# A change to a kernel

A Trainium2 kernel in raw Bass. Each change is traced through the code before it is run; then its result is given, and at the end why.

## The inputs

From the reference program:

~~~python
D_MODEL = 1024
BATCH = 1
SEQ = 1024
DEPTH = 1
HEAD_DIM = 128
ATTN_GROUPS = ((128, 1), (512, 4), (2048, 16))
N_GROUPS = 3
HEADS_PER_GROUP = 4
ATTN_QKV_W = N_GROUPS * HEADS_PER_GROUP * HEAD_DIM
ATTN_OUT = HEADS_PER_GROUP * HEAD_DIM
CONV_CH = 512
CONV_WIDTH = 31
N_MEM = 256
N_XHEADS = 4
XATTN_W = N_XHEADS * HEAD_DIM
N_BRANCH = 3
D_FF = 2816
FFN_CONV_WIDTH = 3
N_BUCKETS = 32
MAX_DISTANCE = 2048
N_REL_HEADS = N_GROUPS * HEADS_PER_GROUP
RMS_EPS = 1e-6
LN_EPS = 1e-5
N_IN = 3 * ATTN_QKV_W + 2 * CONV_CH + XATTN_W + N_BRANCH * D_MODEL
IN_SPLITS = (ATTN_QKV_W, 2 * ATTN_QKV_W, 3 * ATTN_QKV_W,
             3 * ATTN_QKV_W + CONV_CH, 3 * ATTN_QKV_W + 2 * CONV_CH,
             3 * ATTN_QKV_W + 2 * CONV_CH + XATTN_W)
kernel_name = "hybrid_gated_dilated_conformer_block"
_drawn_inputs = setup_inputs
def setup_inputs(seed: int = 0) -> dict:
    key = jax.random.key(seed)
    ks = iter(jax.random.split(key, 32))
    nrm = lambda shape, scale: scale * jax.random.normal(next(ks), shape, jnp.float32)
    L = DEPTH
    return {
        "x": nrm((BATCH, SEQ, D_MODEL), 1.0),
        "mem": nrm((BATCH, N_MEM, D_MODEL), 1.0),
        "rel_bias_table": nrm((N_BUCKETS, N_REL_HEADS), 0.2),
        "attn_norm_w": 1.0 + nrm((L, D_MODEL), 0.02),
        "w_in": nrm((L, D_MODEL, N_IN), D_MODEL ** -0.5),
        "b_gate": nrm((L, N_BRANCH * D_MODEL), 0.02),
        "q_norm_w": 1.0 + nrm((L, N_GROUPS, HEAD_DIM), 0.02),
        "k_norm_w": 1.0 + nrm((L, N_GROUPS, HEAD_DIM), 0.02),
        "w_attn_o": nrm((L, ATTN_OUT, D_MODEL), ATTN_OUT ** -0.5),
        "conv_dw_w": nrm((L, CONV_WIDTH, CONV_CH), CONV_WIDTH ** -0.5),
        "conv_dw_b": nrm((L, CONV_CH), 0.02),
        "conv_ln_w": 1.0 + nrm((L, CONV_CH), 0.02),
        "conv_ln_b": nrm((L, CONV_CH), 0.02),
        "w_conv_o": nrm((L, CONV_CH, D_MODEL), CONV_CH ** -0.5),
        "mem_norm_w": 1.0 + nrm((L, D_MODEL), 0.02),
        "w_mem_kv": nrm((L, D_MODEL, 2 * XATTN_W), D_MODEL ** -0.5),
        "xq_norm_w": 1.0 + nrm((L, HEAD_DIM), 0.02),
        "xk_norm_w": 1.0 + nrm((L, HEAD_DIM), 0.02),
        "w_cross_o": nrm((L, XATTN_W, D_MODEL), XATTN_W ** -0.5),
        "w_out": nrm((L, D_MODEL, D_MODEL), D_MODEL ** -0.5),
        "ffn_norm_w": 1.0 + nrm((L, D_MODEL), 0.02),
        "w_up": nrm((L, D_MODEL, 2 * D_FF), D_MODEL ** -0.5),
        "ffn_conv_w": nrm((L, FFN_CONV_WIDTH, 2 * D_FF), FFN_CONV_WIDTH ** -0.5),
        "ffn_conv_b": nrm((L, 2 * D_FF), 0.02),
        "w_down": nrm((L, D_FF, D_MODEL), D_FF ** -0.5),
    }
def setup_inputs(seed=0):
    import zlib
    import numpy as np
    out = dict(_drawn_inputs(seed))
    spreads = {}
    factors = {'rel_bias_table': 4.21,
     'attn_norm_w': 6.904,
     'b_gate': 8.0,
     'q_norm_w': 8.0,
     'k_norm_w': 8.0,
     'conv_dw_b': 22.068,
     'conv_ln_w': 33.485,
     'conv_ln_b': 35.491,
     'mem_norm_w': 8.0,
     'xq_norm_w': 8.0,
     'xk_norm_w': 8.0,
     'ffn_norm_w': 15.25,
     'ffn_conv_b': 15.006}
    for name, (base, spread) in spreads.items():
        noise = np.random.default_rng([zlib.crc32(name.encode()), seed]).standard_normal(out[name].shape)
        drawn = base * np.exp(spread * noise) if base else spread * noise
        out[name] = __import__('jax').numpy.asarray(drawn.astype(out[name].dtype))
    for name, factor in factors.items():
        out[name] = (out[name] * factor).astype(out[name].dtype)
    return out
~~~

## The kernel

This version passes the check below. Parts that the changes do not touch are left out, as marked.

~~~python
import math
from contextlib import ExitStack
import numpy as np
import concourse.bass as bass
from concourse import mybir
F32 = mybir.dt.float32
F32R = mybir.dt.float32r
ALU = mybir.AluOpType
ACT = mybir.ActivationFunctionType
AX = mybir.AxisListType
P = 128
S = 1024
D = 1024
NT = S // P
KT = D // P
CW = 512
HD = 128
NH = 4
NG = 3
# ... lines 20 to 23 left out
CONV_CH = 512
FT = CONV_CH // P
N_MEM = 256
MT = N_MEM // P
# ... lines 28 to 60 left out
SLOTS_BRANCH = 3 * RING
BASE_BRANCH = BASE_CROSS + RING
# ... lines 63 to 85 left out
def build(nc, x, mem, rel_bias_table, attn_norm_w, w_in, b_gate, q_norm_w, k_norm_w, w_attn_o, conv_dw_w,
# ... lines 87 to 93 left out
    with ctx:
        bottom = (nc.sbuf_base + 63) // 64 * 64
        def at(name, offset, shape, dt=F32):
            return nc.alloc_sbuf_tensor_at(name, [P] + shape, dt, offset=bottom + offset)
# ... lines 98 to 119 left out
        FREE = (STATS + 536 + 511) // 512 * 512
        psum = ctx.enter_context(nc.psum_tensor("psum", [P, 8, CW], F32))
        def banks(b, n=2):
            return psum[:, b:b + n, :].rearrange("p b c -> p (b c)")
# ... lines 124 to 126 left out
        def sem(name):
            return ctx.enter_context(nc.semaphore(name))
# ... lines 129 to 147 left out
        def splits_act(act, turn, first=0, end=RING):
            for pos in range(first, end):
                split_hi(act, turn, pos)
        def splits_dve(dve, turn, first=0, end=RING):
# ... lines 152 to 175 left out
        def three(pe, dst, lhs, rhs, first, last):
            nc.tensor.matmul(dst, lhs[1], rhs[0], start=first, stop=False, skip_group_check=True)
            nc.tensor.matmul(dst, lhs[0], rhs[1], start=False, stop=False, skip_group_check=True)
            return nc.tensor.matmul(dst, lhs[0], rhs[0], start=False, stop=last, skip_group_check=True)
        gemm_done = sem("gemm_done")
        gemm_freed = sem("gemm_freed")
        def token_gemm(pe, index, turn, lhs, first, last, between=None):
            if index >= 2:
                pe.wait_ge(gemm_freed, index - 1)
            for k in range(KT):
                if first:
                    wait_slot(pe, turn, k)
                mm = three(pe, psum[:, index % 2, :], lhs(k), (whi[:, k, :], wlo[:, k, :]), k == 0, k == KT - 1)
# ... lines 189 to 194 left out
        def wait_gemm(eng, index):
            if index < 2 * MT:
                chunk, last = index // MT, index % MT == MT - 1
            else:
                chunk, last = 2 + (index - 2 * MT) // NT, (index - 2 * MT) % NT == NT - 1
# ... lines 200 to 256 left out
        def rows_pe_bank(pe, r, b, k):
# ... lines 258 to 262 left out
            for i in range(r.batch):
                mm = nc.tensor.transpose(psum[:, r.bank(b, k), i * P:(i + 1) * P],
# ... lines 265 to 272 left out
        def rows_act_hi(act, r, b, which=range(KT)):
            for n, w, src, hi, _ in rows_parts(r, b, which):
                act.wait_ge(row_tr, n + 1)
                nc.scalar.activation(hi, src, ACT.Copy, scale=w).then_inc(row_hi, 1)
        def rows_dve_lo(dve, r, b, which=range(KT)):
# ... lines 278 to 340 left out
        hn_lo = sem("hn_lo")
        s_done = sem("s_done")
        s_read = sem("s_read")
# ... lines 344 to 350 left out
        o_done = sem("o_done")
        o_read = sem("o_read")
        o_stored = [sem("o_stored_even"), sem("o_stored_odd")]
# ... lines 354 to 358 left out
        b_hi = sem("b_hi")
# ... lines 360 to 365 left out
        def norm_dve_sum(dve, n, sq):
            dve.wait_ge(hn_sq, n + 1)
            nc.vector.tensor_reduce(sumsq[:, 0:NH], sq[:].rearrange("p (h d) -> p h d", h=NH), AX.X,
                                    ALU.add).then_inc(hn_ss, 1)
        def norm_pool(pool, n):
            pool.wait_ge(hn_ss, n + 1)
            nc.gpsimd.tensor_scalar(meansq[:, 0:NH], sumsq[:, 0:NH], 1.0 / HD, RMS_EPS, ALU.mult,
                                    ALU.add).then_inc(hn_ms, 1)
# ... lines 374 to 384 left out
        def norm_pe(pe, n, index, qn):
            pe.wait_ge(gemm_freed, index + 1)
            if n >= 1:
                pe.wait_ge(hn_lo, n)
# ... lines 389 to 397 left out
        def norm_dve_lo(dve, n, wcol, hi, lo):
            dve.wait_ge(hn_hi, n + 1)
            nc.vector.scalar_tensor_tensor(lo, bank2_heads, vecs[:, wcol:wcol + 1], hi.bitcast(F32), ALU.mult,
                                           ALU.subtract).then_inc(hn_lo, 1)
        def values_hi(act, n, index, hi):
            wait_gemm(act, index)
            nc.scalar.copy(hi, psum[:, index % 2, :]).then_inc(v_hi_done, 1)
# ... lines 405 to 411 left out
        def memory_stage():
            def sync(sp):
                sp.dma_start(mem_rows[:], mem.rearrange("(t p) d -> p t d", p=P)).then_inc(mem_loaded, 16)
                sp.dma_start(ident[:], identity).then_inc(ident_loaded, 16)
                for src, dst in param_loads:
                    sp.dma_start(dst, src).then_inc(params_loaded, 16)
                load_turns(sp, 0, 1)
                for src, dst in bias_param_loads:
                    sp.dma_start(dst, src).then_inc(bias_params_loaded, 16)
                for b in range(2):
                    half = slice(b * NT // 2, (b + 1) * NT // 2)
# ... lines 423 to 426 left out
                sp.wait_ge(lines_copied, NG)
# ... lines 428 to 490 left out
            def tensor(pe):
# ... lines 492 to 525 left out
                        rows_pe_bank(pe, xr, 0, (k + 4) % KT)
                token_gemm(pe, MT, 1, mem_tiles[0], True, False, lambda k: between_values(0, k))
                bias_line(1)
                token_gemm(pe, MT + 1, 1, mem_tiles[1], False, True, lambda k: between_values(1, k))
# ... lines 530 to 538 stand in the diff
        sq = at("sq", off, [CW])
        qn = at("qn", off + 2048, [CW])
        qT = [at("q_hi", off + 4096, [NH, P], F32R), at("q_lo", off + 6144, [NH, P], F32R)]
        sc = at("sc", off + 8192, [NH, 2 * P])
        hankel = at("hankel", off + 8192, [NH, 2 * P])
        pt = [at("pt_hi", off + 12288, [2 * NH * P], F32R), at("pt_lo", off + 16384, [2 * NH * P], F32R)]
# ... lines 545 to 551 stand in the diff
        x_sq = at("x_sq", X_ROWS, [CW])
        x_qn = at("x_qn", X_ROWS + 2048, [CW])
        glu_sig = at("glu_sig", FREE, [FT, S])
        W_HALF = NU // 2
        w_sums = nc.dram_tensor("w_sums", (W_HALF, 4, P, CW), F32).ap()
# ... lines 557 to 559 left out
        for turn in range(BASE_ATT // RING, BASE_ATT // RING + 3 * NG):
# ... lines 561 to 575 left out
        def w_sums_dve(dve, n, which):
# ... lines 577 to 580 left out
            for j in which:
                if j:
                    dve.wait_ge(t_sum, 4 * n + j)
                dst, a, b = ((b11, b12, b11), (b12, b22, b12), (b22, b22, b11), (b21, b21, b22))[j]
                nc.vector.tensor_tensor(dst, a, b, ALU.subtract).then_inc(t_sum, 1)
        class Tile:
            def __init__(self, kind, g, t, i):
                self.kind, self.g, self.t = kind, g, t
                self.index = 2 * MT + i
                self.turn = BASE_CROSS // RING if kind == "X" else BASE_ATT // RING + i // NT
                self.n = MT + 2 * NT * g + (NT if kind == "Q" else 0) + t
                self.v = MT + NT * g + t
                self.a = NT * g + t
                self.prev = kind == "Q" and (t > 0 if g == 0 else t % 2 == 1 if g == 1 else False)
                self.width = 2 * P if self.prev or kind == "X" else P
# ... lines 596 to 601 stand in the diff
        for g in range(NG):
            for kind in "KVQ":
# ... lines 604 to 609 stand in the diff
        GROUP_TILES = range(0, N_TILES - NT)
        CROSS_TILES = range(N_TILES - NT, N_TILES)
        def tile_of(part, i, kinds):
            return tiles[i] if i in part and tiles[i].kind in kinds else None
        def rows_of(tl):
            g, t = tl.g, tl.t
            if g == 0:
                return group_out[g][t * P:(t + 1) * P, :]
            if g == 1:
# ... lines 619 to 627 stand in the diff
        sig_done = sem("sig_done")
        val_done = sem("val_done")
        prod_done = sem("prod_done")
        sum_done = sem("sum_done")
        def feature_half(pe, bank, slots, acts, f, half, first, last, done, between=None):
            for k, s in enumerate(slots):
                turn, pos = s // RING, s % RING
                if first:
                    wait_slot(pe, turn, pos)
                mm = three(pe, psum[:, bank + half, :],
                           (whi[:, pos, f * P:(f + 1) * P], wlo[:, pos, f * P:(f + 1) * P]),
                           (acts[0][:, k, half * CW:(half + 1) * CW], acts[1][:, k, half * CW:(half + 1) * CW]),
                           k == 0, k == len(slots) - 1)
                if last:
                    mm.then_inc(w_freed, 1)
                elif half == 1 and k == len(slots) - 1:
                    mm.then_inc(done, 1)
# ... lines 645 to 656 left out
        def gate_features(pe, before, slots, step=None, start=0):
# ... lines 658 to 665 left out
        def value_features(pe, before, slots, acts):
            for f in range(4):
                n = before + f
                if n >= 2:
                    pe.wait_ge(prod_done, n - 1)
# ... lines 671 to 694 left out
        def conv_step(dve, n):
            f, tap = conv_list[n]
            w, total, src = conv_weight(f, tap), conv_sum[f], u[:, f, tap:tap + S]
            if tap < CONV_W - 1 and (f, tap + 1) in conv_list:
                dve.wait_ge(conv_done, conv_list.index((f, tap + 1)) + 1)
            if tap == CONV_W - 1:
                dve.wait_ge(pad_set, 1)
                dve.wait_ge(prod_done, f + 1)
# ... lines 703 to 715 left out
        def tiles_pe(pe, part, filler):
            first, end = part[0], part[-1] + 1
            for i in range(first, end + 4):
                if i < end:
# ... lines 720 to 722 left out
                    if tl.kind == "X" and tl.t == 0:
                        pe.wait_ge(sig_done, FT - 1)
# ... lines 725 to 728 left out
                    token_gemm(pe, tl.index, tl.turn, tl.lhs, tl.t == 0, tl.last, between)
                    if tl.kind == "V" and tl.t == 0:
                        pe.wait_ge(bias_loaded, 16 * (tl.g + 1))
                        if tl.g >= 1:
                            pe.wait_ge(s_read, NT * tl.g)
                        for j in range(2):
                            mm = nc.tensor.matmul(psum[:, 3 + j, :], mirror_sb[:],
                                                  hankel[:, 2 * j:2 * j + 2, :].rearrange("p h c -> p (h c)"),
                                                  start=True, stop=True)
                        mm.then_inc(bias_flipped, 1)
                else:
# ... lines 740 to 745 stand in the diff
                tl = tile_of(part, i - 1, "KQX")
# ... lines 747 to 752 stand in the diff
                    pe.wait_ge(hn_lo, tl.n + 1)
                    if tl.kind == "Q":
                        if tl.a >= 1:
                            pe.wait_ge(s_read, tl.a)
                        if tl.t == 0:
                            pe.wait_ge(bias_ready, tl.g + 1)
                        c0 = (tl.t - tl.prev) * P
                        keys = [k[:, :, c0:c0 + tl.width] for k in kT]
                    else:
                        if tl.t == 0:
                            pe.wait_ge(s_read, tl.a)
                            pe.wait_ge(kv_loaded, 16 * 4)
                            pe.wait_ge(prod_done, FT)
                        else:
# ... lines 767 to 774 stand in the diff
                    if tl.kind == "Q":
                        pe.wait_ge(p_done, tl.a + 1)
                    else:
# ... lines 778 to 780 left out
                    for h in range(NH):
                        for kt in range(tl.width // P):
                            c = (h * tl.width // P + kt) * P
                            tr = nc.tensor.transpose(banks(5)[:, c:c + P], tl.sc[:, h, kt * P:(kt + 1) * P], ident[:])
                    tr.then_inc(tp_done, 1)
# ... lines 786 to 808 stand in the diff
            for i in range(first, end + 5):
                tl = tile_of(part, i, "KVQX")
                if tl:
                    if 2 <= i <= 3:
                        rows_act_hi(act, xr, 1, range(4 * i - 8, 4 * i - 4))
                    if tl.last:
                        splits_act(act, tl.turn + 1, 0, RING - 1)
                    if tl.kind == "V":
                        if tl.t == 0 and tl.g:
                            act.wait_ge(o_done, tl.a)
                        values_hi(act, tl.v, tl.index, vT[0][:, tl.t, :])
                    else:
                        norm_act_square(act, tl.n, tl.index, tl.sq)
                    if tl.last:
# ... lines 823 to 827 left out
                tl = tile_of(part, i - 1, "QX")
                if tl:
                    norm_act_hi(act, tl.n, tl.qcol, tl.qT[0][:], (s_done, tl.a) if tl.a else None)
                tl = tile_of(part, i - 2, "QX")
                if tl:
                    act.wait_ge(m_done, tl.a + 1)
                    src = tl.sc
                    if tl.kind == "X":
                        act.wait_ge(tp_done, tl.a)
                        src = heads_scores
                    for h in range(NH):
                        e = nc.scalar.activation(tl.sc[:, h, 0:tl.width], src[:, h, 0:tl.width], ACT.Exp,
                                                 bias=softstat[:, tl.a % 4, 1, h:h + 1],
                                                 accum_out=softstat[:, tl.a % 4, 0, h:h + 1])
                    e.then_inc(p_done, 1)
                tl = tile_of(part, i - 3, "QX")
                if tl:
                    act.wait_ge(tp_done, tl.a + 1)
                    if tl.a >= 1:
                        act.wait_ge(o_done, tl.a)
                    c = NH * tl.width
                    nc.scalar.copy(tl.pt[0][:, 0:c], banks(5)[:, 0:c]).then_inc(pt_hi_done, 1)
                tl = tile_of(part, i - 2, "X")
                if tl:
                    act.wait_ge(l_recip, tl.t + 1)
                    for h in range(NH):
                        e = nc.scalar.activation(tl.sc[:, h, :], tl.sc[:, h, :], ACT.Copy,
                                                 scale=recip_l[:, tl.a % 2, h:h + 1])
                    e.then_inc(p_scaled, 1)
                tl = tile_of(part, i - 5, "Q")
                if tl:
                    act.wait_ge(o_read, tl.a + 1)
                    dst = rows_of(tl)
# ... lines 861 to 878 stand in the diff
            for tl in (tiles[i] for i in part):
                if tl.kind != "V":
                    norm_pool(pool, tl.n)
        def tiles_dve(dve, part, free_time):
            first, end = part[0], part[-1] + 1
            for i in range(first, end + 4):
                tl = tile_of(part, i, "KVQX")
                if tl:
                    if 2 <= i <= 3:
                        rows_dve_lo(dve, xr, 1, range(4 * i - 8, 4 * i - 4))
                    if tl.last:
                        splits_dve(dve, tl.turn + 1, 0, RING - 1)
                    if tl.kind == "V":
                        values_lo(dve, tl.v, tl.index, vT[0][:, tl.t, :], vT[1][:, tl.t, :])
# ... lines 893 to 896 left out
                    if tl.kind == "V" and tl.t == 1:
                        dve.wait_ge(bias_flipped, tl.g + 1)
                        nc.vector.tensor_copy(bias[:].rearrange("p h c -> p (h c)"),
                                              banks(3)).then_inc(bias_ready, 1)
                tl = tile_of(part, i - 1, "K")
                if tl:
                    norm_dve_lo(dve, tl.n, V_KNORM + tl.g, key_cols(kT[0], tl.t), key_cols(kT[1], tl.t))
                tl = tile_of(part, i - 1, "QX")
                if tl:
                    norm_dve_lo(dve, tl.n, tl.qcol, tl.qT[0][:], tl.qT[1][:])
                tl = tile_of(part, i - 2, "QX")
                if tl:
                    dve.wait_ge(s_done, tl.a + 1)
                    src = heads_scores
                    if tl.a >= 4 and tl.a - 4 < NG * NT:
                        dve.wait_ge(o_stored[tl.a % 2], per_tile * ((tl.a - 4) // 2 + 1))
                    if tl.kind == "Q":
                        if tl.a >= 1:
                            dve.wait_ge(tp_done, tl.a)
# ... lines 916 to 923 stand in the diff
                tl = tile_of(part, i, "KQX")
                if tl:
                    norm_dve_scale(dve, tl.n, tl.index, tl.qn)
                free_time()
                tl = tile_of(part, i - 2, "X")
# ... lines 929 to 931 left out
                tl = tile_of(part, i - 3, "QX")
                if tl:
                    c = NH * tl.width
# ... lines 935 to 945 stand in the diff
                    for n in reversed(W_SUM_WINDOWS[tl.turn]) if tl.turn in W_SUM_WINDOWS else ():
                        order = sorted(W_SUM_WINDOWS[tl.turn]).index(n)
                        if (tl.t - 2) // 2 == order:
                            w_sums_dve(dve, n, (0, 1) if tl.t % 2 == 0 else (2, 3))
                free_time()
        def glu_sigmoid(act, f):
            wait_feature(act, gate_done, f)
            nc.scalar.activation(glu_sig[:, f, :], banks(f % 2 * 2), ACT.Sigmoid).then_inc(sig_done, 1)
        def attention_stage():
            def sync(sp):
                def load_blocks(turn, n):
                    par, pos0 = W_SUM_SLOTS[n]
                    for j, (k, col) in enumerate(((n, 0), (n, 1), (n + W_HALF, 0), (n + W_HALF, 1))):
# ... lines 959 to 981 left out
                sp.wait_ge(hn_lo, MT)
                sp.wait_ge(gemm_freed, 2 * MT)
                for src, dst in zip(new_kv, kv_dram):
                    sp.dma_start(dst, src[:].bitcast(F32)).then_inc(kv_stored, 16)
# ... lines 986 to 1001 left out
            def scalar(act):
                def first_sigmoid():
                    act.wait_ge(s_done, A_Q)
# ... lines 1005 to 1011 left out
        def glu_stage():
            def sync(sp):
                load_turns(sp, turn_glu + 1, turn_glu + 2)
                sp.wait_ge(o_done, A_Q)
                for src, dst in zip(kv_dram, mkT + mv):
                    sp.dma_start(dst[:].bitcast(F32), src).then_inc(kv_loaded, 16)
                load_turns(sp, turn_glu + 2, turn_glu + 3)
            def tensor(pe):
                gate_features(pe, 0, glu_slots, start=2)
                pe.wait_ge(o_read, A_Q)
                pe.wait_ge(pt_lo_done, A_Q)
                value_features(pe, 0, range(BASE_GLU + RING, BASE_GLU + 2 * RING), act_pair)
            def scalar(act):
                glu_sigmoid(act, 1)
                for j in range(2):
                    act.wait_ge(o_stored[j], per_tile * NG * NT // 2)
# ... lines 1028 to 1033 left out
            def vector(dve):
                dve.wait_ge(o_done, A_Q)
                nc.vector.memset(u[:, :, 0:PAD], 0.0).then_inc(pad_set, 1)
                splits_dve(dve, turn_glu + 1)
                for f in range(4):
# ... lines 1039 to 1042 left out
                    nc.vector.tensor_tensor(u[:, f, PAD:PAD + S], banks(4 + f % 2 * 2), glu_sig[:, f, :],
                                            ALU.mult).then_inc(prod_done, 1)
# ... lines 1045 to 1049 left out
        def cross_stage():
            first = BASE_BRANCH
# ... lines 1052 to 1059 left out
            def scalar(act):
                def first_sigmoid():
                    act.wait_ge(s_done, A_ALL)
                    wait_feature(act, gate_done, 4)
                    nc.scalar.activation(merged[:, 0, :], banks(0), ACT.Sigmoid, bias=gate_col(2, 0)).then_inc(sig_done, 1)
# ... lines 1065 to 1071 left out
        off = FREE + 65536 + FT * (S + 32) * 4
# ... lines 1073 to 1076 left out
        c_low, c_total, c_recip = (at(name, FREE + 65536 + 3 * S * 4 + 768 + i * 128, [NT, NH])
                                   for i, name in enumerate(("c_low", "c_total", "c_recip")))
        c_shift, c_exp, c_le, c_f = (at(name, FREE + 65536 + 3 * S * 4 + 1152 + i * 384, [NG, NT, NH])
                                     for i, name in enumerate(("c_shift", "c_exp", "c_le", "c_f")))
# ... lines 1081 to 1086 left out
        ln_back = sem("ln_back")
        sw_done = sem("sw_done")
        grp_loaded = [sem("grp_loaded_even"), sem("grp_loaded_odd")]
        gstat_loaded = sem("gstat_loaded")
# ... lines 1091 to 1097 stand in the diff
        def channels_norm_pe(pe, s):
            if s in LN_STEPS:
                q = LN_STEPS.index(s)
                if q == 0:
                    pe.wait_ge(conv_done, N_CONV)
                    pe.wait_ge(prod_done, 4 + KT)
                else:
                    pe.wait_ge(ln_normed, q - 1)
                for f in range(FT):
# ... lines 1107 to 1116 left out
        def channels_norm_dve(dve, q):
# ... lines 1118 to 1123 left out
            if q >= 2:
                t = q - 2
                dve.wait_ge(b_hi, NT + t + 1)
# ... lines 1127 to 1134 left out
        def channels_norm_pool(pool, q):
            if q < NT:
                m = moments[:, q % 2, :]
                pool.wait_ge(ln_aggr, q + 1)
                nc.gpsimd.tensor_scalar(m[:, 2:3], m[:, 1:2], 1.0, LN_EPS, ALU.mult, ALU.add).then_inc(ln_eps, 1)
                pool.wait_ge(ln_eps, q + 1)
                nc.gpsimd.tensor_tensor(m[:, 3:4], m[:, 2:3], minus_half[:, 0:1], ALU.pow).then_inc(ln_rstd, 1)
        def channels_norm_act(act, q):
            if 1 <= q <= NT:
# ... lines 1144 to 1147 left out
                for f in range(FT):
                    w, b = (vecs[:, v + f:v + f + 1] for v in (V_LN_W, V_LN_B))
                    z = nc.scalar.activation(swz[:, t % 2, f, :], psum[:, 6 + t % 2, f * P:(f + 1) * P], ACT.Silu,
                                             bias=b, scale=w)
                z.then_inc(sw_done, 1)
                act.wait_ge(sw_done, t + 1)
                nc.scalar.copy(bact_tile(0, t), swz[:, t % 2]).then_inc(b_hi, 1)
        def groups_mean_sync(sp):
            for j in range(2):
                sp.wait_ge(o_stored[j], per_tile * NG * NT // 2)
            sp.wait_ge(sum_done, KT)
            for g in range(NG):
# ... lines 1160 to 1166 left out
                        sp.wait_ge(cmb_tr, t - 1)
                    sp.dma_start(grp[:, t % 2, g, :], group_out[g][t * P:(t + 1) * P, 0:CW]
                                 ).then_inc(grp_loaded[t % 2], 16)
# ... lines 1170 to 1176 stand in the diff
            sums, neg = gstat[:, :, :, 0:NH], gstat[:, :, :, NH:]
            chained(nc.vector.tensor_tensor(c_low[:], neg[:, 0], neg[:, 1], ALU.min), 1)
            chained(nc.vector.tensor_tensor(c_low[:], c_low[:], neg[:, 2], ALU.min), 2)
            for g in range(NG):
                last = nc.vector.tensor_tensor(c_shift[:, g], c_low[:], neg[:, g], ALU.subtract)
            last.then_inc(cmb_min, 1)
            dve.wait_ge(cmb_exp, 1)
            for g in range(NG):
                last = nc.vector.tensor_tensor(c_le[:, g], c_exp[:, g], sums[:, g], ALU.mult)
            chained(last, 3)
            chained(nc.vector.tensor_tensor(c_total[:], c_le[:, 0], c_le[:, 1], ALU.add), 4)
            chained(nc.vector.tensor_tensor(c_total[:], c_total[:], c_le[:, 2], ALU.add), 5)
            chained(nc.vector.reciprocal(c_recip[:], c_total[:]), 6)
            for g in range(NG):
                last = nc.vector.tensor_tensor(c_f[:, g], c_exp[:, g], c_recip[:], ALU.mult)
            last.then_inc(cmb_weights, 1)
        def groups_mean_dve(dve, q):
# ... lines 1194 to 1196 left out
            if q < NT:
                dve.wait_ge(cmb_first, q + 1)
                mean = grp[:, q % 2, 0, :]
                for g in (1, 2):
                    if g == 2:
                        dve.wait_ge(cmb_part, q + 1)
                    for h in range(NH):
                        cols = slice(h * HD, (h + 1) * HD)
                        last = nc.vector.scalar_tensor_tensor(mean[:, cols], grp[:, q % 2, g, cols],
                                                              c_f[:, g, q, h:h + 1], mean[:, cols], ALU.mult, ALU.add)
                    last.then_inc(cmb_part if g == 1 else cmb_done, 1)
            if 1 <= q <= NT:
                t = q - 1
                dve.wait_ge(b_hi, 2 * NT + t + 1)
                nc.vector.tensor_tensor(bact_tile(1, t), bank_channels(4 + t % 2), bact_tile(0, t).bitcast(F32),
                                        ALU.subtract).then_inc(b_lo, 1)
        def groups_mean_act(act, q):
# ... lines 1214 to 1217 left out
            if q < NT:
                act.wait_ge(grp_loaded[q % 2], 16 * NG * (q // 2 + 1))
                for h in range(NH):
                    cols = grp[:, q % 2, 0, h * HD:(h + 1) * HD]
                    last = nc.scalar.activation(cols, cols, ACT.Copy, scale=c_f[:, 0, q, h:h + 1])
                last.then_inc(cmb_first, 1)
            if 1 <= q <= NT:
                t = q - 1
                act.wait_ge(cmb_tr, t + 1)
                nc.scalar.copy(bact_tile(0, t), bank_channels(4 + t % 2)).then_inc(b_hi, 1)
        def groups_mean_pe(pe, s):
            if s >= 20 and (s - 20) % 5 == 0 and (s - 20) // 5 < NT:
# ... lines 1230 to 1233 left out
                else:
                    pe.wait_ge(prod_done, 4 + 2 * KT)
# ... lines 1236 to 1248 left out
        def merged_hi(act, ks):
            for k in ks:
                wait_feature(act, gate_done, 3 + 3 * KT)
                act.wait_ge(sum_done, KT + k + 1)
                nc.scalar.copy(act_hi[:, k, :], merged[:, k, :]).then_inc(m_hi, 1)
# ... lines 1254 to 1263 left out
        def branch_stage(b, gate):
            first = BASE_BRANCH + b * SLOTS_BRANCH
# ... lines 1266 to 1295 left out
            def gate_sigmoid(act, f):
# ... lines 1297 to 1300 left out
                elif b == 0 and f < 4:
                    act.wait_ge(o_done, A_ALL)
# ... lines 1303 to 1306 left out
                if b >= 1 and f >= 4:
                    act.wait_ge(prod_done, n - 3)
# ... lines 1309 to 1311 left out
                nc.scalar.activation(sig_at(f), quarters(pair(n)), ACT.Sigmoid, bias=gate_col(gate, f)).then_inc(sig_done, 1)
# ... lines 1313 to 1332 left out
            def branch_product(dve, f):
# ... lines 1334 to 1336 left out
                nc.vector.tensor_tensor(sig_at(f), quarters(pair(n, 4)), sig_at(f), ALU.mult).then_inc(prod_done, 1)
                if b >= 1:
                    dve.wait_ge(prod_done, n + 1)
                    nc.vector.tensor_tensor(quarters(merged[:, f, :]), quarters(merged[:, f, :]), sig_at(f),
                                            ALU.add).then_inc(sum_done, 1)
# ... lines 1342 to 1375 left out
        HB = H_BATCH * P
# ... lines 1377 to 1406 left out
        H_LAST_BANKS = (2, 3, 6, 7)
# ... lines 1408 to 1431 left out
        def h_pe_bank(pe, b, k):
# ... lines 1433 to 1435 left out
            for i in range(H_BATCH):
                mm = nc.tensor.transpose(psum[:, (2, 3, 6, 7)[k % 4], i * P:(i + 1) * P],
# ... lines 1438 to 1452 left out
        def h_last_pe(pe, k):
            for i in range(H_BATCH):
                mm = nc.tensor.transpose(psum[:, H_LAST_BANKS[k // 2], k % 2 * HB + i * P:k % 2 * HB + (i + 1) * P],
# ... lines 1456 to 1535 left out
        def up_slot(i, part, ahead=False):
            return u_next[part][:, i - 1] if ahead else (u_hi, u_lo)[part][:, i - 1]
        def up_act_hi(act, U, half_U, par, i, ahead=False):
            first = isinstance(U, int) and U == 0
# ... lines 1540 to 1571 left out
        def up_s1(act, U, par):
            first = isinstance(U, int) and U == 0
# ... lines 1574 to 1577 left out
        def up_q1(act, U, par):
            first = isinstance(U, int) and U == 0
# ... lines 1580 to 1583 left out
        def up_q2(act, U, par):
            first = isinstance(U, int) and U == 0
# ... lines 1586 to 1607 left out
        def up_base(act, kind, U, half_U, par):
# ... lines 1609 to 1618 left out
            src, dst = (yg, g_buf[par]) if kind else (yv, value)
            nc.scalar.activation(dst[:], src[:], ACT.Copy, scale=up_param(V_FW + 4 * NU, kind, U)
                                 ).then_inc(base_g if kind else base_v, 1)
        def up_taps(dve, kind, U, par):
            src, dst = (yg, g_buf[par]) if kind else (yv, value)
# ... lines 1624 to 1642 left out
        def up_mul(pe, U, par, i, ahead=False, between=None):
            pe.wait_ge(up_lo[i], U + 1)
            bank = (BANK_B if i == 2 else BANK_E if i in (7, 4) else BANK_A)[par]
            for k in range(HALF_K):
                mm = three(pe, psum[:, bank, :], [up_slot(i, part, ahead)[:, k, :] for part in range(2)],
# ... lines 1648 to 1676 left out
        def w_out_stage():
# ... lines 1678 to 1688 left out
            def tensor(pe):
                pe.wait_ge(sig_done, 4 + 3 * KT)
                for j in range(2):
                    for t in range(NT):
                        tile = act_tile(slice(t * P, (t + 1) * P))
                        between = None
                        if j == 0 and t == 0:
                            def lhs(k, tile=tile):
                                pe.wait_ge(m_lo, k + 1)
                                return tile(k)
                        else:
                            lhs = tile
# ... lines 1701 to 1769 left out
        DOWN_ORDER = (2, 1, 7, 6, 4, 5, 3)
# ... lines 1771 to 1801 left out
        DOWN_B = {1: (0, 0), 2: (1, 0), 3: (1, 1), 4: T4, 5: T1, 6: T2, 7: T3}
# ... lines 1803 to 1852 left out
        def up_stage():
            LAST = NU - 1
# ... lines 1855 to 1905 left out
            def pair_act(act, U, half_U, half_next, par):
                np = 1 - par
                start = isinstance(U, int) and U == 0
                last = isinstance(U, int) and U == LAST
# ... lines 1910 to 1953 left out
            def pair_dve(dve, U, half_next, par):
                np = 1 - par
                start = isinstance(U, int) and U == 0
                last = isinstance(U, int) and U == LAST
# ... lines 1958 to 2009 left out
        def down_stage():
            def sync(sp):
                def load_block(step):
# ... lines 2013 to 2016 left out
                    if p in (1, 2, 3):
                        half, col = DOWN_B[p]
                        src = piece(w_down, half * W_HALF + k, col * CW)
                    else:
                        src = w_sums[k, DOWN_B[p]]
# ... lines 2022 to 2086 left out
            PRODUCT = {2: (BANKS_E, True, None, 1), 1: (BANKS_A, True, None, 1), 7: (BANKS_E, True, 0, 4),
# ... lines 2088 to 2090 left out
            def tensor(pe):
                for n, p in enumerate(DOWN_ORDER):
                    bank_set, fresh, read, _ = PRODUCT[p]
                    for k in range(W_HALF):
# ... lines 2095 to 2098 left out
                        for t in range(4):
# ... lines 2100 to 2106 left out
                            mm = three(pe, psum[:, bank_set[t], :], (a_hi[pos][:, tok], a_lo[pos][:, tok]),
# ... lines 2108 to 2116 left out
            def vector(dve):
                def add_product(n):
                    bank_set, _, _, q = PRODUCT[DOWN_ORDER[n]]
# ... lines 2120 to 2182 left out
~~~

## The check

Each version is built for the chip and then run in the instruction-level simulator with its race detector on. The run must end, and the outputs must be finite and agree with the reference within bounds. A version can fail by a data race, a semaphore race, a deadlock, NaN or inf, wrong values, a read of memory that it has not written, or a refusal by the build. The simulator fills memory that was never written with NaN and refuses most reads of bytes that still belong to an earlier tile.

## Change 1, to the kernel above

~~~diff
--- before.py
+++ after.py
@@ -530,9 +530,11 @@
                 bias_line(2)
             return sync, tensor, scalar, gpsimd, vector
         off = FREE
-        kT = [at("k_hi", off, [NH, S], F32R), at("k_lo", off + 16384, [NH, S], F32R)]
-        vT = [at("v_hi", off + 32768, [NT, CW], F32R), at("v_lo", off + 49152, [NT, CW], F32R)]
+        k_both = at("k_both", off, [2, NH, S], F32R)
+        v_both = at("v_both", off + 32768, [2, NT, CW], F32R)
+        kT, vT = ([a[:, part] for part in range(2)] for a in (k_both, v_both))
         bact = [at("bact_hi", FREE, [FT, S], F32R), at("bact_lo", FREE + 16384, [FT, S], F32R)]
+        bact_raw = at("bact_raw", FREE + 16384, [FT, S])
         mkT = [at("mk_hi", FREE + 32768, [NH, N_MEM], F32R), at("mk_lo", FREE + 36864, [NH, N_MEM], F32R)]
         mv = [at("mv_hi", FREE + 40960, [MT, CW], F32R), at("mv_lo", FREE + 45056, [MT, CW], F32R)]
         off += 65536
@@ -545,7 +547,8 @@
         bias = at("bias", off + 20480, [NH, 2 * P])
         ob = at("ob", off + 24576, [2, CW])
         merged = at("merged", FREE + 32768, [KT, S])
-        x_pt = [at("x_pt_hi", FREE + 49152, [2 * NH * P], F32R), at("x_pt_lo", FREE + 53248, [2 * NH * P], F32R)]
+        x_pt_both = at("x_pt_both", FREE + 49152, [2, 2 * NH * P], F32R)
+        x_pt = [x_pt_both[:, part] for part in range(2)]
         x_sc = at("x_sc", FREE + 57344, [NH, 2 * P])
         x_qT = [at("x_q_hi", FREE + 61440, [NH, P], F32R), at("x_q_lo", FREE + 63488, [NH, P], F32R)]
         X_ROWS = FREE + 65536 + FT * (S + 32) * 4 + 2 * S * 4
@@ -596,6 +599,9 @@
                 self.qcol = V_QS + g
                 self.lhs = act_tile(slice(t * P, (t + 1) * P)) if kind == "X" else group_tile(g, t)
                 self.last = t == NT - 1
+                self.paired = kind == "Q" or kind == "X" and t < NT - 2
+                self.low_bank = 6 if kind == "Q" and g == NG - 1 else 2
+                self.narrow = kind == "Q" and self.width == P
                 self.sq, self.qn, self.qT, self.sc, self.pt = (
                     (x_sq, x_qn, x_qT, x_sc, x_pt) if kind == "X" else (sq, qn, qT, sc, pt))
         tiles = []
@@ -604,6 +610,7 @@
                 tiles += [Tile(kind, g, t, len(tiles) + t) for t in range(NT)]
         tiles += [Tile("X", NG, t, len(tiles) + t) for t in range(NT)]
         N_TILES = len(tiles)
+        NARROW = [tl.a for tl in tiles if tl.narrow]
         assert tiles[NT - 1].index == 2 * MT + NT - 1
         A_Q = NG * NT
         A_ALL = A_Q + NT
@@ -619,9 +626,25 @@
                 return group_out[g].rearrange("(b p r) c -> r b p c", r=4, p=P)[t // 2, t % 2]
             return group_out[g].rearrange("(p r) c -> r p c", r=8)[t]
         per_tile = 2 * 16
+        cmb_step = sem("cmb_step")
+        def pair_bank(tl, h):
+            return psum[:, tl.low_bank if h < 2 else 7, h % 2 * 2 * P:(h % 2 + 1) * 2 * P].rearrange(
+                "p (z d) -> p z d", z=2)
+        def pair_parts(tl):
+            view = psum[:, tl.low_bank:8:7 - tl.low_bank, :].rearrange("p b (h z d) -> p b h z d", h=2, z=2)
+            return view[:, :, :, 0, :], view[:, :, :, 1, :]
+        def by_bank(a):
+            return a.rearrange("p (b h) d -> p b h d", b=2)
+        def two(pe, dst, one, both, other, first, last):
+            nc.tensor.matmul(dst, one, both, start=first, stop=False, skip_group_check=True)
+            return nc.tensor.matmul(dst[:, 0, :], other, both[:, 0, :], start=False, stop=last, skip_group_check=True)
         heads_scores = banks(3).rearrange("p (h c) -> p h c", h=NH)
         def bact_tile(part, t):
             return bact[part][:, :, t * P:(t + 1) * P]
+        def raw_tile(t):
+            return bact_raw[:, :, t * P:(t + 1) * P]
+        def pair_dst(tl):
+            return ob[:, tl.t % 2, :].rearrange("p (h d) -> p h d", h=NH) if tl.kind == "Q" else raw_tile(tl.t)
         def bank_channels(b):
             return psum[:, b, :].rearrange("p (f t) -> p f t", f=FT)
         gate_done = sem("gate_done")
@@ -740,6 +763,8 @@
                     j = i - end
                     if j == 2:
                         pe.wait_ge(hn_lo, tiles[end - 1].n + 1)
+                        if tiles[end - 1].kind == "X":
+                            pe.wait_ge(o_read, 2 * tiles[end - 3].a + 2)
                     if j == 3:
                         pe.wait_ge(p_done, tiles[end - 1].a + 1)
                     filler(j)
@@ -747,6 +772,9 @@
                 if tl:
                     if tl.kind == "X" and tl.t == 0:
                         pe.wait_ge(sig_done, FT)
+                    earlier = tile_of(part, i - 5, "QX")
+                    if earlier and earlier.paired:
+                        pe.wait_ge(o_read, 2 * earlier.a + 2)
                     norm_pe(pe, tl.n, tl.index, tl.qn)
                 tl = tile_of(part, i - 2, "QX")
                 if tl:
@@ -767,8 +795,13 @@
                             pe.wait_ge(p_done, tl.a)
                         keys = [k[:] for k in mkT]
                     for h in range(NH):
-                        mm = three(pe, banks(3)[:, h * 256:h * 256 + tl.width], (tl.qT[0][:, h, :], tl.qT[1][:, h, :]),
-                                   (keys[0][:, h, :], keys[1][:, h, :]), True, True)
+                        dst = banks(3)[:, h * 2 * P:(h + 1) * 2 * P]
+                        if tl.narrow:
+                            mm = two(pe, dst.rearrange("p (z d) -> p z d", z=2), tl.qT[0][:, h, :],
+                                     k_both[:, :, h, c0:c0 + P], tl.qT[1][:, h, :], True, True)
+                        else:
+                            mm = three(pe, dst[:, 0:tl.width], (tl.qT[0][:, h, :], tl.qT[1][:, h, :]),
+                                       (keys[0][:, h, :], keys[1][:, h, :]), True, True)
                     mm.then_inc(s_done, 1)
                 tl = tile_of(part, i - 3, "QX")
                 if tl:
@@ -786,23 +819,33 @@
                 tl = tile_of(part, i - 4, "QX")
                 if tl:
                     pe.wait_ge(pt_lo_done, tl.a + 1)
-                    if tl.kind == "Q" or tl.t == 0:
-                        if tl.a >= 1:
-                            pe.wait_ge(o_read, tl.a)
-                    else:
+                    if tl.last and tl.kind == "X":
                         pe.wait_ge(b_lo, tl.t)
+                    elif tl.a >= 1:
+                        pe.wait_ge(o_read, 2 * tl.a)
+                    if tl.paired and tl.low_bank == 2:
+                        pe.wait_ge(hn_lo, max(other.n for other in tiles[:i] if other.kind != "V") + 1)
                     for h in range(NH):
                         for j in range(tl.width // P):
                             c = (h * tl.width // P + j) * P
                             probs = [half[:, c:c + P] for half in tl.pt]
+                            ends = j == 0, j == tl.width // P - 1
+                            if tl.paired:
+                                dst = pair_bank(tl, h)
+                                if tl.kind == "Q":
+                                    mm = two(pe, dst, probs[0], v_both[:, :, tl.t - tl.prev + j, h * HD:(h + 1) * HD],
+                                             probs[1], *ends)
+                                else:
+                                    vals = [half[:, j, h * HD:(h + 1) * HD] for half in mv]
+                                    mm = two(pe, dst, vals[0], x_pt_both[:, :, c:c + P], vals[1], *ends)
+                                continue
                             if tl.kind == "Q":
                                 vals = [half[:, tl.t - tl.prev + j, h * HD:(h + 1) * HD] for half in vT]
                                 lhs, rhs = probs, vals
                             else:
                                 vals = [half[:, j, h * HD:(h + 1) * HD] for half in mv]
                                 lhs, rhs = vals, probs
-                            mm = three(pe, psum[:, 7, h * HD:(h + 1) * HD], lhs, rhs, j == 0,
-                                       j == tl.width // P - 1)
+                            mm = three(pe, psum[:, 7, h * HD:(h + 1) * HD], lhs, rhs, *ends)
                     mm.then_inc(o_done, 1)
         def tiles_act(act, part, at_tail):
             first, end = part[0], part[-1] + 1
@@ -861,18 +904,25 @@
                     act.dma_start(dst[:, 0:CW], ob[:, tl.t % 2, :]).then_inc(o_stored[tl.t % 2], 16)
                     act.dma_start(dst[:, CW:], softstat[:, tl.a % 4, :, :].rearrange(
                         "p a h -> p (a h)")).then_inc(o_stored[tl.t % 2], 16)
-                tl = tile_of(part, i - 4, "Q")
-                if tl:
+                tl = tile_of(part, i - 4, "QX")
+                if tl and tl.paired:
                     act.wait_ge(o_done, tl.a + 1)
-                    if tl.a >= 2:
+                    if tl.kind == "Q" and tl.a >= 2:
                         act.wait_ge(o_stored[tl.a % 2], per_tile * (tl.a // 2))
-                    nc.scalar.copy(ob[:, tl.t % 2, :], psum[:, 7, :]).then_inc(o_read, 1)
+                    if tl.kind == "X" and tl.t == 0:
+                        act.wait_ge(prod_done, FT)
+                    nc.scalar.copy(by_bank(pair_dst(tl)), pair_parts(tl)[0]).then_inc(o_read, 1)
                 tl = tile_of(part, i - 4, "X")
                 if tl:
-                    act.wait_ge(o_done, tl.a + 1)
                     if tl.t == 0:
                         act.wait_ge(prod_done, FT)
-                    nc.scalar.copy(bact_tile(0, tl.t), bank_channels(7)).then_inc(b_hi, 1)
+                    if tl.paired:
+                        act.wait_ge(o_read, 2 * tl.a + 2)
+                        src = raw_tile(tl.t)
+                    else:
+                        act.wait_ge(o_done, tl.a + 1)
+                        src = bank_channels(7)
+                    nc.scalar.copy(bact_tile(0, tl.t), src).then_inc(b_hi, 1)
                 if i == end + 2:
                     at_tail()
         def tiles_pool(pool, part):
@@ -916,8 +966,12 @@
                         if tl.t == 0:
                             dve.wait_ge(bias_ready, tl.g + 1)
                         src = tl.sc[:, :, 0:tl.width]
-                        nc.vector.tensor_tensor(src, heads_scores[:, :, 0:tl.width], bias[:, :, 2 * P - tl.width:],
-                                                ALU.add).then_inc(s_read, 1)
+                        more = bias[:, :, 2 * P - tl.width:]
+                        if tl.narrow:
+                            nc.vector.tensor_tensor(src, heads_scores[:, :, P:2 * P], more, ALU.add).then_inc(cmb_step, 1)
+                            dve.wait_ge(cmb_step, NARROW.index(tl.a) + 1)
+                            more = src
+                        nc.vector.tensor_tensor(src, heads_scores[:, :, 0:tl.width], more, ALU.add).then_inc(s_read, 1)
                         dve.wait_ge(s_read, tl.a + 1)
                     nc.vector.tensor_reduce(softstat[:, tl.a % 4, 1, :], src, AX.X, ALU.max,
                                             negate=True).then_inc(m_done, 1)
@@ -935,11 +989,17 @@
                     dve.wait_ge(pt_hi_done, tl.a + 1)
                     nc.vector.tensor_tensor(tl.pt[1][:, 0:c], banks(5)[:, 0:c], tl.pt[0][:, 0:c].bitcast(F32),
                                             ALU.subtract).then_inc(pt_lo_done, 1)
+                tl = tile_of(part, i - 4, "QX")
+                if tl and tl.paired:
+                    dve.wait_ge(o_read, 2 * tl.a + 1)
+                    dst = by_bank(pair_dst(tl))
+                    nc.vector.tensor_tensor(dst, pair_parts(tl)[1], dst, ALU.add).then_inc(o_read, 1)
                 free_time()
                 tl = tile_of(part, i - 4, "X")
                 if tl:
                     dve.wait_ge(b_hi, tl.t + 1)
-                    nc.vector.tensor_tensor(bact_tile(1, tl.t), bank_channels(7), bact_tile(0, tl.t).bitcast(F32),
+                    nc.vector.tensor_tensor(bact_tile(1, tl.t), raw_tile(tl.t) if tl.paired else bank_channels(7),
+                                            bact_tile(0, tl.t).bitcast(F32),
                                             ALU.subtract).then_inc(b_lo, 1)
                 tl = tile_of(part, i, "KVQ")
                 if tl and 2 <= tl.t < 6:
@@ -1091,7 +1151,6 @@
         cmb_min = sem("cmb_min")
         cmb_first = sem("cmb_first")
         cmb_exp = sem("cmb_exp")
-        cmb_step = sem("cmb_step")
         cmb_done = sem("cmb_done")
         cmb_tr = sem("cmb_tr")
         LN_STEPS = [5 + 11 * q // 2 for q in range(NT)]
@@ -1170,7 +1229,7 @@
         def group_weights_dve(dve):
             def chained(ins, n):
                 ins.then_inc(cmb_step, 1)
-                dve.wait_ge(cmb_step, n)
+                dve.wait_ge(cmb_step, len(NARROW) + n)
             def each(a):
                 return a[:].unsqueeze(1).to_broadcast([P, NG, NT, NH])
             dve.wait_ge(gstat_loaded, 16 * NG)
~~~

### Trace

1. The hunks, in order.
   - Buffers: `k_both`, `v_both` and `x_pt_both` replace hi/lo pairs at the same offsets. `bact_raw` lies over `bact_lo`.
   - Tile: gains `paired` (all Q, and X with t < 6), `low_bank` (6 for Q of group 2, else 2), and `narrow` (Q of width 128), counted by `NARROW`.
   - Helpers: `pair_bank`, `pair_parts`, `by_bank`, `two`, `raw_tile`, `pair_dst`. `cmb_step` is created earlier.
   - PE: new `o_read` waits in the drain and before `norm_pe`. Narrow scores use `two` in banks 3-4. Outputs use `low_bank` and bank 7, with thresholds of `2 * tl.a` and an `hn_lo` wait.
   - ACT: copies the z=0 halves to `ob` or `bact_raw`, and increments `o_read`. X then copies raw to `bact_hi`.
   - DVE: narrow scores take two adds. A second add on z=1 also increments `o_read`. The `b_lo` source changes.
   - `group_weights_dve`: `cmb_step` thresholds rise by `len(NARROW)`.

2. Layout. [2, NH, S] F32R is 2·4·1024·4 = 32768 bytes, so `k_both[:, 1]` begins at off + 16384, the old `k_lo`. `v_both[:, 1]` begins at off + 49152, and `x_pt_both[:, 1]` at FREE + 53248. Writers through `kT`, `vT` and `x_pt` fill the same handles that `two` reads, so each of these three new names has a writer.

3. Arithmetic of `two`. The first matmul gives one·hi in z=0 and one·lo in z=1; the second adds other·hi to z=0. The sum z0 + z1 is the former three products. Does a second head in a bank lose bits it needs? `start` clears the whole bank's bits, not its data. Head 0 has finished every j before head 1 starts, as `for h` is the outer loop. Head 0's data stays.

4. Banks and operands. `low_bank:8:7 - low_bank` is 2:8:5 = {2, 7}, or 6:8:1 = {6, 7}. In group 2 every Q is 128 wide, so transposes fill 4·128 = 512 columns, bank 5 alone; bank 6 is free there. Each DVE add has one PSUM input and one SBUF input, within the limit of one PSUM tensor that the Trainium skill states on its PSUM page. Writes are fp32 into SBUF.

5. `cmb_step`. Narrow tiles number 1 (g=0), 4 (g=1) and 8 (g=2), so 13. Each waits for its own index + 1. The later chain waits 13 + n, and all increments shown come from DVE. Counts agree.

6. `o_read` producers. Tile a gets 2a+1 from ACT and 2a+2 from DVE, where DVE waits `2 * tl.a + 1`. PE's output for tile a waits `2 * tl.a`, so ACT's copy of tile a, behind `o_done`, comes after both increments of tile a−1. No increments can swap. Q ends at 48, and X t=0 waits 2·24 = 48.

7. Deadlock question: in PE iteration i, `norm_pe` waits for both reads of tile i−5. That tile's output matmul is in PE iteration i−1, and its reads are at ACT and DVE iteration i−1. Those need only PE work of iteration i−1 or earlier. In the X drain, j=2 waits for tile t=5 (`end - 3`), whose output was issued at j=1. X t=7 waits `b_lo` ≥ 7. No cycle appears.

8. Bank 2 sharing. Output into bank 2 waits for `hn_lo` of the latest normalised tile, whose DVE read ends before. The next `norm_pe` waits for `o_read` of the tile four positions back. Both directions are covered.

9. Existing `o_read` waiters. The Q store in `tiles_act`, outside every hunk, still reads:
   `act.wait_ge(o_read, tl.a + 1)` then `act.dma_start(dst[:, 0:CW], ob[:, tl.t % 2, :])`.
   With two increments per tile, completion of tile a is 2a+2, not a+1. For a=0 the wait is for 1, which ACT's copy alone meets. Is the DVE add ordered by another path?

10. First and middle trips. Tile a at index i−5 is stored in ACT iteration i. In that iteration `norm_act_hi` of a Q tile i−1 comes first and needs PE's `norm_pe` of tile i−1, which waited `2 * earlier.a + 2` for exactly tile i−5. So where tile i−1 is Q, another path orders the store. For the last four tiles of groups 0 and 1, tile i−1 is a K; its ACT lines are left out and are not counted either way.

11. Last trips. `GROUP_TILES` is 0..71, end = 72, and Q tile 71 has a = 23. Index 69 (a=21), i=74: the earlier `pt` copy of tile 71 waits `o_done` ≥ 23, so PE had passed `o_read` ≥ 44, the full count of a=21. It is ordered.
    Index 71: ACT's iteration 75 issues `nc.scalar.copy(by_bank(pair_dst(tl)), ...)` after `o_done` ≥ 24. DVE's iteration 75 waits `o_read` ≥ 47, then reads and rewrites `ob[:, 1, :]`, making 48. ACT's iteration 76 has `tile_of` empty for i, i−1, i−2, i−3 and i−4. It meets only the store's wait of `o_read` ≥ 24, long since passed, as PE needed 46 before tile 71's output. `at_tail` runs at i = 74, before both.

12. The DMA of `ob[:, 1, :]` may therefore start while the ACT copy, and then the DVE add, are still writing. ACT program order does not wait for the copy: the Trainium skill says on its DMA page that semaphore waits happen on the issuing sequencer before dispatch, and the wait here is already satisfied. No edge leads from the add to the DMA. Index 70 looks the same at i=75 (wait 23), except that left-out lines of `first_sigmoid` stand between; the finding rests on index 71.

13. A second stale count is in `glu_stage`: `pe.wait_ge(o_read, A_Q)` asks 24 where 48 means finished. `pt_lo_done` ≥ 24 does not cover the output reads. DVE multiplies `banks(4 + f % 2 * 2)`, so feature 1 lands in banks 6 and 7, from which ACT and DVE are still to read tile 71. Only the length of feature 0 separates them, not a semaphore.

14. Remaining X path. The raw copy waits `prod_done` FT at t=0, `bact_hi` waits `o_read` 2a+2, and the `bact_lo` subtraction waits `b_hi` and rewrites its own input bytes in place. This closes.

15. Weighing: operands, layouts, bits and counts for the new instructions hold. Two old waits kept one-per-tile thresholds. The store of the last Q tile is unordered against the copy and the add on every schedule, and is met before the GLU bank overlap. The forecast is a data race on `ob`; stale output rows would be its effect on values.

Verdict before the run: it fails with a data race (chance of passing: 4 in 100).

### Result

The version failed with a data race.

~~~text
RaceCondition: Single-core race (core 0)
READ(ob_102) without proper synchronization with prior op WRITE(ob_102) which is Activation instruction #443, but this READ is only synchronized with Activation instructions through #439. The current op is SDMA packets on HWDGE queue of Activation (qActDynamicHW) engines 0,1,2,3,4,5,6,7,8,9,10,11,12,13,14,15 (#44 on engine 0).
Prior Instruction I-10762 : ACT TensorCopy wait:S[o_stored_even]>=352 out=[dt.float32@ob_102_set:[[1024, 128], [1, 512]]] in=[dt.float32@psum_set+3072:[[4096, 128], [256, 4], [1, 128]]]  update:S[o_read]++1
Current Instruction I-10767 : ACT DMACopy wait:S[o_read]>=23 out=[dt.float32@group_out2_set+3120:[[4160, 128], [1, 512]]] in=[dt.float32@ob_102_set:[[1024, 128], [1, 512]]] queue=qActDynamicHW mode=Copy oob_is_err=True cce_op=AluOpType.bypass single_packet=False ant_dge_precooked=True  update:S[o_stored_even]+=16
~~~

## Trying a fix

Steps 9 and 12 found it: I-10767 is the `ob` store of tile a=22, index 70, waiting 23; I-10762, its copy, waited 352 = 32·11. The store needs 2a+2, here 46. Step 13's stale `A_Q` wait needs 48, so both thresholds are mended.

~~~diff
--- before.py
+++ after.py
@@ -900,5 +900,5 @@
                 tl = tile_of(part, i - 5, "Q")
                 if tl:
-                    act.wait_ge(o_read, tl.a + 1)
+                    act.wait_ge(o_read, 2 * tl.a + 2)
                     dst = rows_of(tl)
                     act.dma_start(dst[:, 0:CW], ob[:, tl.t % 2, :]).then_inc(o_stored[tl.t % 2], 16)
@@ -1079,5 +1079,5 @@
             def tensor(pe):
                 gate_features(pe, 0, glu_slots, start=2)
-                pe.wait_ge(o_read, A_Q)
+                pe.wait_ge(o_read, 2 * A_Q)
                 pe.wait_ge(pt_lo_done, A_Q)
                 value_features(pe, 0, range(BASE_GLU + RING, BASE_GLU + 2 * RING), act_pair)
~~~

Only the DVE add brings `o_read` to 2a+2, so the DMA follows both writes of `ob`, and GLU outputs follow the last reads of banks 6 and 7. The add of index i−5 sits in DVE iteration i−1 and needs nothing from ACT iteration i, so no cycle shows; 48 is reached after tile 71. The remaining risk is a stale count in left-out lines or a hidden race in the X path. Chance of passing: 87 in 100.

The patched version passed the check.

The run shows that the two counts together pass the check; the patched version was not run on a chip. The `tl.a` hunk cures the reported fault by holding the store behind the copy and the add. The `A_Q` hunk was not tested alone. The one run with its old wait failed at `ob`, so it does not show whether that wait was enough; likely slot waits, whose lines are left out, already covered it. The change stays whole; ACT now waits for the add before each store. The printed lines show no further place to mend.

## Why change 1 failed

Where no other path orders the accesses, a count wait must ask for a value that cannot be reached before the last needed increment. With two increments per tile, by ACT's copy and then DVE's add, that is 2a + 2, by the code's own lines. Before the change one increment per tile, made by the copy itself, made `tl.a + 1` right.

A chip would be exposed too. By the Trainium skill's DMA page, the issuing sequencer does the semaphore wait before dispatch, so a satisfied wait holds nothing back. The DMA could store rows without the copy or the add.

The trace in hindsight. The forecast of a data race on `ob` was right. Step 9 decided it, by setting the unchanged `tl.a + 1` against two increments per tile. The report came at index 70, which step 12 had set aside for the left-out lines of `first_sigmoid`; the message shows that they do not order the copy before the store. Step 11's case of index 71 follows from the same count but was not reported.

One sentence likely does not hold: step 13 says that only the length of feature 0, not a semaphore, separates feature 1's matmuls from the reads of tile 71. The value features use the slots of turn `turn_glu + 1`, whose low halves `splits_dve(dve, turn_glu + 1)` makes in `glu_stage`, behind tile 71's add in DVE's program order. That add itself waited for ACT's copy. PE likely waits for those halves before feature 0, in `wait_slot`, whose body is left out. The stale count in `pe.wait_ge(o_read, A_Q)` is real, but by those slot waits it need not be a race; the one run that had it failed first at `ob` and does not settle this. The patched version asks for `2 * A_Q`.

Step 10 leans on unprinted lines of `norm_act_hi` and leaves open the stores followed by K tiles. The first report coming only at a = 22 suggests that they were ordered.

To carry over. When a change alters how often a semaphore rises per tile, list every wait on it in the whole kernel, outside the diff as well, and recompute each threshold. Test the last tiles of the drain, where no later tile's waits cover a stale count.
